# A change to a kernel

A Trainium2 kernel in raw Bass. Each change is traced through the code before it is run; then its result is given, and at the end why.

## The inputs

From the reference program:

~~~python
D_MODEL = 2048
BATCH = 1
SEQ = 256
DEPTH = 2
N_EVEN = (DEPTH + 1) // 2
N_ODD = DEPTH // 2
D_HY = D_MODEL // 2
D_SC = D_MODEL // 2
HY_STREAMS = 3
SC_STREAMS = 3
D_IN = HY_STREAMS * D_HY + SC_STREAMS * D_SC
SHORT_W = 3
FILTER_BANDS = 16
EMB_DIM = 1 + 2 * FILTER_BANDS
FILTER_HIDDEN = 64
DECAY_TARGET = 1e-2
FAST_DECAY_PCT = 0.3
SLOW_DECAY_PCT = 1.5
POOL_WINDOWS = (2, 4, 8, 16)
N_POOL_GROUPS = len(POOL_WINDOWS)
D_POOL_G = D_MODEL // N_POOL_GROUPS
D_FF = 4 * D_MODEL
NORM_EPS = 1e-6
DEPTH_2 = 1
MEM_LEN = 256
EPS = 1e-6
Q_BLOCK = 128
NEG_BIG = 1e9
MLA_HEADS = 8
MLA_NOPE = 128
MLA_ROPE = 64
MLA_V = 128
MLA_Q_RANK = 512
MLA_KV_RANK = 512
ROPE_THETA = 10000.0
NSA_HEADS = 4
NSA_DK = 192
NSA_DV = 128
CMP_LEN = 32
CMP_STRIDE = 16
SLC_LEN = 64
SLC_TOPN = 16
WIN = 512
MEM_HEADS = 4
MEM_DH = 128
MLA_WIDTH = MLA_HEADS * MLA_V
NSA_WIDTH = NSA_HEADS * NSA_DV
MEM_WIDTH = MEM_HEADS * MEM_DH
MIX_WIDTH = MLA_WIDTH + NSA_WIDTH + MEM_WIDTH
def setup_inputs(seed=0):
    out = dict(first_inputs(seed))
    for name, value in second_inputs(seed + 1).items():
        if name != "x":
            out[name + "_2"] = value
    return out
def setup_inputs(seed=0):
    import zlib
    import numpy as np
    out = dict(_drawn_inputs(seed))
    spreads = {}
    factors = {'mem_2': 4.235,
     'norm_g_2': 8.0,
     'q_norm_g_2': 8.0,
     'kv_norm_g_2': 26.039,
     'cmp_pe_k_2': 153.062,
     'cmp_pe_v_2': 200.0,
     'cmp_w1k_2': 8.0,
     'cmp_w2k_2': 8.0,
     'mem_norm_g_2': 8.0,
     'w_mem_kv_2': 4.011,
     'final_norm_g_2': 177.197}
    for name, (base, spread) in spreads.items():
        noise = np.random.default_rng([zlib.crc32(name.encode()), seed]).standard_normal(out[name].shape)
        drawn = base * np.exp(spread * noise) if base else spread * noise
        out[name] = __import__('jax').numpy.asarray(drawn.astype(out[name].dtype))
    for name, factor in factors.items():
        out[name] = (out[name] * factor).astype(out[name].dtype)
    return out
~~~

## The kernel

This version passes the check below. Parts that the changes do not touch are left out, as marked.

~~~python
import math
from contextlib import ExitStack
import numpy as np
import concourse.bass as bass
from concourse import mybir
T, D = 256, 2048
def shape_constants():
    f = np.arange(256)
    s = np.arange(256)
    th = np.pi * (2 * f[None, :] + 1) * s[:, None] / 512.0
    par = np.concatenate([s[0::2], s[1::2]])
    C, S = np.cos(th)[par, 0:128], -np.sin(th)[par, 0:128]
# ... lines 13 to 29 left out
    keep = u <= p + 128
# ... lines 31 to 38 left out
    def rows(a):
        a = np.asarray(a, np.float32)
        return np.ascontiguousarray(a.reshape(2, 128, -1).transpose(1, 0, 2).reshape(128, -1))
    return {
# ... lines 43 to 46 left out
        "c_pool": np.concatenate([rows(a) for a in pool], 1),
        "c_rope": np.concatenate([rows(np.cos(ra)), rows(np.sin(ra))], 1),
        "c_mask": np.ascontiguousarray(np.concatenate(masks, 1).astype(np.float32)),
        "c_cmp": rows(cb),
        "c_km": rows(kc),
# ... lines 52 to 71 left out
HEAD_ORDER = [8, 9, 10, 11, 0, 1, 2, 3, 12, 13, 14, 15, 4, 5, 6, 7]
Z_ORDER = [8, 9, 10, 11, 2, 3, 4, 5, 6, 7, 0, 1]
def laid_out(i):
# ... lines 75 to 104 left out
    o["w_o2"] = tile_w(np.concatenate([wo[128 * h:128 * h + 128] for h in HEAD_ORDER], 0), 512)
# ... lines 106 to 117 left out
    o["rows"] = np.stack([g[0, 1], g[0, 3], i["pool_scale"][0], g[1, 1], g[1, 3], i["final_norm_g_2"]], 0)
    o["w_f1"], o["w_f2"] = i["hy_filt_w1"][0], i["hy_filt_w2"][0]
    o["w_f3"] = np.concatenate([i["hy_filt_w3"][0], i["hy_filt_b3"]], 0)
    o["hy_bias"] = i["hy_bias"]
    return o
f32, f32r = mybir.dt.float32, mybir.dt.float32r
# ... lines 124 to 130 stand in the diff
FIRST = 3
BEHIND = 3
WHOLE = "w_ck", "w_cv"
NE = 6
TWO_PI_A, TWO_PI_B, MAGIC = 6.28125, 2 * math.pi - 6.28125, 12582912.0
def v3(ap, k):
    return ap.rearrange("p (k n) -> p k n", k=k)
class Memory:
    def __init__(self, nc, ctx):
# ... lines 140 to 151 left out
        self.R_g, self.R_gr = both("R_g", 4096)
        self.R_s, self.R_sr = both("R_s", 4096)
# ... lines 154 to 158 left out
        self.half = sb("half", 2)
        self.STAT = sb("STAT", 256)
        self.P = [ctx.enter_context(nc.psum_tensor(f"P{i}", [128, 512], f32)) for i in range(8)]
        R_h, R_f, R_fr, R_m, R_mr, R_g, R_s, cols, st = (
            self.R_h, self.R_f, self.R_fr, self.R_m, self.R_mr, self.R_g, self.R_s, self.cols, self.st)
        self.HH, self.HL = v3(R_h[:, 0:4096], 16), v3(R_h[:, 4096:8192], 16)
        self.GA = [lambda c, n=n: cols[:, 16 * n + c:16 * n + c + 1] for n in range(6)]
        self.M = v3(R_m[:, :], 2)
        self.SUMA = st[:, 8:16].rearrange("p (t g) -> p t g", t=2)
# ... lines 168 to 170 left out
        self.R1, self.R2, self.R3, self.R4 = st[:, 26:28], st[:, 28:30], st[:, 6:8], st[:, 30:32]
        self.XT = v3(R_g[:, :], 16)
        self.f_emb, self.f_w1, self.f_w2 = R_s[0:33, 2048:2304], R_s[0:33, 2304:2368], R_s[0:64, 2368:2432]
        self.f_a, self.f_b = v3(R_f[:, 0:2048], 2), v3(R_f[:, 2048:4096], 2)
        self.f_win, self.f_w3 = v3(R_f[:, 4096:6144], 2), R_f[0:65, 6144:8192]
        self.f_h1, self.f_h2 = R_s[0:64, 2432:2688], R_s[0:65, 2688:2944]
        self.f_t, self.f_u = R_s[0:64, 2944:3200], R_s[0:64, 3200:3456]
        self.brow = R_m[0:1, 0:1024]
        self.cB1, self.cB2, self.cFR = (cols[0:64, 224 + k:225 + k] for k in range(3))
        self.DFT = v3(R_s[:, 0:256], 2), v3(R_s[:, 256:512], 2)
        self.IC, self.IS = v3(R_s[:, 512:768], 2), v3(R_s[:, 768:1024], 2)
        self.Kr, self.Ki = v3(R_m[:, 0:2048], 2), v3(R_m[:, 2048:4096], 2)
        self.MH, self.ML = v3(R_fr[:, 0:4096], 16), v3(R_fr[:, 4096:8192], 16)
        self.G0, self.G1 = v3(R_g[:, 0:2048], 8), v3(R_g[:, 2048:4096], 8)
# ... lines 185 to 190 left out
        self.VT = [R_g[:, 512 * k:512 * k + 512] for k in range(4)]
# ... lines 192 to 196 left out
        self.chains = {0: self.chain, 1: self.chain,
                       2: [R_g[:, 2048:4096], R_f[:, 2048:4096], R_s[:, 0:2048], R_f[:, 4096:6144]]}
        self.first_raw = R_f[:, 0:2048]
        self.gain_row = R_f[:, 4096:6144]
        self.SH = [None, v3(R_sr[:, 0:1024], 8), v3(R_gr[:, 2048:3072], 8), self.HH[:, 0:8, 128:256], v3(R_gr[:, 0:1024], 8)]
        self.SL = [None, v3(R_sr[:, 1024:2048], 8), v3(R_gr[:, 3072:4096], 8), self.HL[:, 0:8, 128:256], v3(R_gr[:, 1024:2048], 8)]
        self.S_sum = [None] + [v3(R_m[:, 1024 * n:1024 * n + 1024], 8) for n in (0, 1, 3, 2)]
        self.mem_rows = R_s[:, 2048:4096]
        self.kT_mem, self.v_mem = v3(R_s[:, 2048:3072], 4), v3(R_s[:, 3072:4096], 2)
        self.mem_t = v3(R_s[:, :], 16)
        self.pool_c = v3(R_s[:, 0:2048], 8)
# ... lines 208 to 213 left out
        self.VM = v3(R_g[:, 0:2048], 2)
        self.QR = v3(R_g[:, 2048:3072], 4)
        self.KPE = R_g[:, 3072:3328]
        self.VS, self.VW = v3(R_g[:, 3328:3584], 2), v3(R_g[:, 3584:3840], 2)
        self.GATE = R_g[:, 3840:3864].rearrange("p (t g) -> p t g", t=2)
        self.CB = R_g[:, 3864:3984].rearrange("p (t h c) -> p t h c", t=2, h=4)
        self.CMK = R_g[:, 3984:4096]
        self.QNSA = v3(R_s[:, 0:1536], 6)
        self.KCA, self.KCB = R_s[:, 0:256], R_s[:, 256:512]
        self.kp_t = [R_s[:, 512 + 128 * t:640 + 128 * t] for t in range(2)]
        self.kc_t = [R_s[:, 768 + 128 * t:896 + 128 * t] for t in range(2)]
        self.qr_t = v3(R_g[:, 0:1024], 2)
# ... lines 226 to 241 left out
        self.CMAX, self.CSUM = cols[:, 232:240], cols[:, 240:248]
        self.QM = v3(R_f[:, 1024:2048], 4)
        self.MASK = v3(R_f[:, 2048:3328], 5)
        self.ACC = v3(R_f[:, 4096:5120], 2)
        self.OH0, self.OL0 = v3(R_fr[:, 6144:7168], 4), v3(R_fr[:, 7168:8192], 4)
# ... lines 247 to 253 stand in the diff
        return self.STAT[:, 8 * (n % 32):8 * (n % 32) + 8]
class Counts:
    def __init__(self, sems):
        self.sems, self.value, self.at = sems, {}, {}
    def restart(self):
# ... lines 259 to 269 left out
class Engine:
# ... lines 271 to 275 left out
    def wait_ge(self, *names):
        for name in names:
            if isinstance(name, list):
                self.wait_ge(*name)
            elif name is not None and self.live:
# ... lines 281 to 291 left out
    accumulate = blocks = centre = cmp_keys = cmp_out = cmp_ready = cmp_softmax = cmp_sum = cmp_take = cmp_turned = cmp_values = \
        cmp_values_out = cols_ready = compress = copy_out = copy_turned = double = filter_hidden = filter_out = \
        filter_sums = final_row = final_scale = finish = first_load = first_table = gate = \
        gated_silu = gated_v = gates = half_dft = half_silu = halved_rstd = halves = head_columns = inverse = key_tails = load_piece = load_tile = \
        masked_exp = memory_out = mla_out = nsa_out = ones_row = pair_scores = plain_exp = plain_parts = pool_scale = pool_windows = \
        product = norm_mean = norm_part = norm_whole = norm_root = relu_square = residual = rope = rope_keys = scale = scaled_parts = scores = side_load = side_taps = sine = sine_of = \
        split_high = split_low = square_sum = store = tile_sum = chain_load = chain_add = combine = operand_sum = times_row = times_row_apart = pads = group_sums = tail_keys = tail_rows = turn = v_times_k = values = warm = y_back = idle
class Pe(Engine):
# ... lines 300 to 303 left out
    def product(self, o, h, l, wh, wl, j, k, first, end, x_ready, free, *done):
        self.wait_ge(x_ready)
        self.wait_ge(("low", j, k))
        if first:
            self.wait_ge(free)
        self.mm(o, h, wh, first, False)
# ... lines 310 to 431 left out
class Act(Engine):
# ... lines 433 to 453 left out
    def square_sum(self, src, dst, o, ready, free, done, **scale):
        self.wait_ge(ready)
        self.wait_ge(free)
        self.e.activation(dst, src, ACT.Square, accum_out=o, **scale).then_inc(*self.inc("act_done", done))
# ... lines 458 to 466 left out
        for z, dst, w, bias, free in zip(zs, dsts, ws, biases, frees):
# ... lines 468 to 473 left out
    def copy_out(self, dst, src, ready, free, done, **scale):
        self.wait_ge(ready)
        self.wait_ge(free)
        self.copy(dst, src, done, **scale)
# ... lines 478 to 486 left out
        self.e.activation(o, src, ACT.Tanh, scale=0.5).then_inc(*self.inc("act_done", (done, "tanh")))
# ... lines 488 to 490 left out
        self.e.activation(o, src, ACT.Tanh, scale=rh).then_inc(*self.inc("act_done", (done, "tanh")))
# ... lines 492 to 508 left out
        self.copy(xs, xs, done, scale=r)
# ... lines 510 to 513 left out
class Dve(Engine):
# ... lines 515 to 519 left out
        op1, done = (op1_done[0], op1_done[1:]) if s1 is not None else (None, op1_done)
# ... lines 521 to 524 left out
    def split_low(self, k, d, hi, raw, low, ready, free, *lows):
        self.wait_ge(("high", k, d))
        self.e.tensor_tensor(low, raw, hi.bitcast(f32), ALU.subtract).then_inc(*self.inc("low_made", *lows))
# ... lines 528 to 531 left out
    def halves(self, done):
        self.e.memset(self.m.half[:, :], -0.5).then_inc(*self.inc("dve_done", done))
# ... lines 534 to 540 left out
    def norm_mean(self, s, y, hf, sums, dim, ready, half_ready, done):
        self.wait_ge(ready)
        if sums.shape[2] > 1:
            self.e.tensor_reduce(s, sums, AX.X, ALU.add).then_inc(*self.inc("dve_done"))
# ... lines 545 to 548 left out
    def norm_part(self, part, sums, dim, ready, done):
        self.wait_ge(ready)
        self.e.tensor_reduce(part, sums, AX.X, ALU.add).then_inc(*self.inc("dve_done"))
# ... lines 552 to 566 left out
    def times_row(self, dst, src, row, ready, done):
        self.wait_ge(ready)
        self.tt(dst, src, row, ALU.mult, done)
# ... lines 570 to 609 left out
    def side_taps(self, zs, dsts, ws, done):
        self.wait_ge((done, "centre"))
        for d, (z, dst, w) in enumerate(zip(zs, dsts, ws)):
            self.stt(dst[:, 1:256], z[:, 0:255], w[0], dst[:, 1:256], ALU.mult, ALU.add, (done, "left", d))
        for d, (z, dst, w) in enumerate(zip(zs, dsts, ws)):
            self.wait_ge((done, "left", d))
# ... lines 616 to 625 left out
    def v_times_k(self, fc, g, ks, ready, free, before, done):
# ... lines 627 to 638 left out
        else:
# ... lines 640 to 645 left out
            self.wait_ge(before)
# ... lines 647 to 662 left out
    def operand_sum(self, o, a, rest, ready, done):
        self.wait_ge(ready)
        for n, (q, op) in enumerate(rest):
            if n:
                self.wait_ge(self.own)
            self.tt(o, o if n else a, q, op, *([done] if n == len(rest) - 1 else []))
# ... lines 669 to 763 left out
    def nsa_out(self, acc, o, s, w, gate, first, ready, before, done):
# ... lines 765 to 767 left out
        self.wait_ge(before)
# ... lines 769 to 778 left out
        for rows in (slice(0, 64), slice(64, 128)):
# ... lines 780 to 820 left out
    def final_row(self, xs, r, row, ready, done):
        self.wait_ge(ready)
        self.stt(xs, xs, r, row, ALU.mult, ALU.mult, done)
class Pool(Engine):
# ... lines 825 to 838 left out
    def side_load(self, sem, o, i, free, done):
        self.wait_ge(free)
        self.e.dma_start(o, i).then_inc(*self.landed(sem, done))
# ... lines 842 to 864 left out
        self.first, self.second, self.parts = first, None, None
# ... lines 866 to 868 left out
def conduct(E, plan, listing):
    m, a, P, EV = E.m, E.a, E.m.P, E.m.EV
    serial = [0]
    def mark(what):
        serial[0] += 1
        return what, serial[0]
# ... lines 875 to 877 left out
    def load_ahead(n=None):
        while at_["load"] < min(len(plan), n or len(plan)) and not listing:
            k = at_["load"]
            name, i, parts, c, kind, more, l, o = plan[k]
# ... lines 882 to 888 left out
    def split_part(k, d, n, low_apart=False):
        name, _, parts, c, kind, more, l, o = plan[k]
# ... lines 891 to 898 left out
        free = None
# ... lines 900 to 954 left out
    def take(name, i=None, kind="load", more=None):
# ... lines 956 to 972 left out
        _, _, parts, c, _, _, l, o = plan[j]
# ... lines 974 to 976 left out
    def release(j, done, hold=False, between=None):
# ... lines 978 to 985 left out
    bank_free, bank_held = [[] for _ in range(8)], set()
# ... lines 987 to 991 left out
    def bank(hold=False):
# ... lines 993 to 1011 left out
    later, extra = [], []
    def nop():
# ... lines 1014 to 1023 left out
    def flush():
        while later:
            later.pop(0)()
    def flush_all():
        while later or extra:
            step()
    def gemm(name, xh, xl, x_names, nk, c, k0=0, steps=1, hold=False, lead=False, tail=False, late=False, behind=4, begun=None):
# ... lines 1031 to 1037 left out
        done, last_products = [None, None], []
        def product(q, j, wh, wl, k, t):
            kk = k0 + 4 * q + k
            while x_names[kk] is None or (isinstance(x_names[kk], list) and x_names[kk][t] is None):
# ... lines 1042 to 1076 left out
    def half_product(name, b, x, ready, tiles, end, onto, aside=nop):
        for n, tile in enumerate(tiles):
# ... lines 1079 to 1082 left out
            for k in range(4):
                kk = 4 * n + k
                while ready(kk) is None:
# ... lines 1086 to 1088 left out
                E.product(P[b][:, :], h, l, wh[:, k, :], wl[:, k, :], j, k, onto is None and n == k == 0, n == 1 and k == 3,
# ... lines 1090 to 1094 left out
    def plain_parts(h, l, p, ready):
        done = mark("parts")
        E.plain_parts(h, l, p, ready, done)
        return done
    def scaled_parts(h, l, p, gains, ready):
        done = mark("parts")
# ... lines 1101 to 1107 stand in the diff
            b, done = bank(), mark("turn")
            E.turn([P[b][:, 256 * d + 128 * t:256 * d + 128 * t + 128] for d in range(2) for t in range(2)],
                   [src(t, c + d) for d in range(2) for t in range(2)], src_names[c // 4], bank_free[b], done)
            place[c] = b, done
            return done
        def end(c, after=None):
# ... lines 1114 to 1119 stand in the diff
                done, _ = scaled_parts(th[:, c:c + 2, :], tl[:, c:c + 2, :], p, [gain(c), gain(c + 1)], ready)
            bank_free[b] = [done]
            names[c] = names[c + 1] = done
            return turned
        return names, [(lambda c=c: turn(c), lambda after=None, c=c: end(c, after)) for c in range(0, n, 2)]
    def in_columns(src, ready, th, tl, gain, c, names):
        names[c], _ = scaled_parts(th[:, c:c + 1, :], tl[:, c:c + 1, :], src.unsqueeze(1), [gain(c)], ready)
    def all_of(parts):
        for turn, _ in parts:
            turn()
        for _, end in parts:
            end()
# ... lines 1132 to 1134 left out
    def rstd(sums, dim, o, ready, t=None, between=nop):
        s, y, u, hf = m.st[:, 0:2], m.st[:, 2:4], m.st[:, 4:6], m.half[:, :]
        if t is not None:
            sums = sums[:, t:t + 1, :]
            s, y, u, hf, o = (q[:, t:t + 1] for q in (s, y, u, hf, o))
        done = mark("rstd")
        E.norm_mean(s, y, hf, sums, dim, ready, half_m, done)
# ... lines 1142 to 1144 left out
    def square_sum(src, o, ready, **scale):
        k, done = ev(), mark("squares")
        E.square_sum(src, EV[k][:, 0:src.shape[1]], o, ready, ev_free[k], done, **scale)
        ev_free[k] = [done]
        return done
    def evac(banks, ready, c=512, scale=m.R1, scale_m=None):
        ks, ms = [], []
        for t in range(2):
            k, done = ev(hold=True), mark("evacuated")
            E.copy_out(EV[k][:, 0:c], P[banks[t]][:, 0:c], [ready, scale_m], ev_free[k], done, scale=scale[:, t:t + 1])
# ... lines 1155 to 1159 left out
        b, done = bank(), mark("turn")
# ... lines 1161 to 1167 left out
    def side_load(sem, o, i, *free):
        done = mark("side load")
        E.side_load(sem, o, i, list(free), done)
        return done
    def load_row(n, slot, *free):
        return side_load(f"row{slot}", m.R_g[:, 2048 * slot:2048 * slot + 2048], a["rows"][n].partition_broadcast(128), *free)
    def x_columns(res, th, tl, gain, filler=None):
        start, get, out_of, squares_of, gained, apart, last_products = res
        x_names, r = [[None, None] for _ in range(4)], []
        names, parts = columns(lambda t, c: m.X[:, t, 128 * c:128 * c + 128], x_names, 16, th, tl, gain)
        sums = []
# ... lines 1179 to 1181 left out
        def squares(gs, end=False):
            for g in gs:
                sums.extend(square_sum(m.piece(t, g), m.SUMB[:, t, g:g + 1], list(x_names[g])) for t in range(2))
            if end:
                r.append(rstd(m.SUMB, D, m.R1, sums))
        def pieces(g):
            both_of(parts[2 * g])
            both_of(parts[2 * g + 1])
        def early(t):
# ... lines 1191 to 1196 left out
            ts = slice(128 * t, 128 * t + 128)
            def end(c, b, turned):
                q = slice(c, c + 2)
                done, each = scaled_parts(th[:, q, ts], tl[:, q, ts], v3(P[b][:, 0:256], 2), [gain(c), gain(c + 1)], turned)
# ... lines 1201 to 1204 left out
            def half(g):
# ... lines 1206 to 1208 left out
        if filler is None:
# ... lines 1210 to 1215 left out
            first, second = early(0)
# ... lines 1217 to 1291 left out
    XT, HH, HL, MH, ML, M, GA = m.XT, m.HH, m.HL, m.MH, m.ML, m.M, m.GA
# ... lines 1293 to 1297 left out
    bank_free[b] = ev_free[k] = [warmed]
# ... lines 1299 to 1359 left out
        done = mark("sine")
        E.sine(P[b][0:64, 0:256], cb, o, ready, done)
        bank_free[b] = [(done, "taken")]
        fl["angle"] = (done, "angle")
    def sine_of(o):
        done = mark("sine")
# ... lines 1366 to 1368 left out
        b, done = bank(), mark("hidden")
# ... lines 1370 to 1374 left out
        b, done, ones = bank(), mark("hidden"), mark("ones")
# ... lines 1376 to 1382 left out
        b, done = bank(), mark("filter")
# ... lines 1384 to 1386 left out
        bank_free[b] = [fl[t, g]]
    def filter_4():
        done = mark("kernels")
        E.filter_sums([fl[0, 2], fl[0, 3]], [fl[t, g] for t in range(2) for g in range(4)], fl["b"], done)
        fl["m"] = [(done, "difference"), (done, "sum")]
    k_names = []
    def half_dft(which, src, d0, d1, ready, dst_free=None):
        be, bo = bank(), bank()
        k, done = ev(), mark("dft")
        E.half_dft(which, src, be, bo, k, d0, d1, ready, [bank_free[be], bank_free[bo]], ev_free[k], dst_free, done)
        bank_free[bo] = [(done, "odd")]
        ev_free[k] = [done]
        bank_free[be] = [done]
        return done
    def k_parts(which, q):
        src = (m.f_win, m.f_b)[which]
# ... lines 1403 to 1406 left out
        g, dst = slice(512 * g, 512 * g + 512), (m.Kr, m.Ki)[which]
        src = m.k_h[which][:, :, g], m.k_l[which][:, :, g]
# ... lines 1409 to 1420 left out
        done = mark("conv")
# ... lines 1422 to 1424 left out
    def gate(o, z, g, ready, free=None):
        done = mark("gated")
        E.gate(o, z, g, ready, free, done)
        return done
    def mixer_columns(kind, c, b, turned):
        z = v3(P[b][:, :], 2)
        if kind in ("x1", "v", "x0"):
# ... lines 1432 to 1435 left out
            if kind == "v":
                k, done = ev(), mark("vx")
                ds = [EV[k][:, 256 * d:256 * d + 256] for d in range(2)]
                ends = conv(zs, ds, ws, bs, turned, [ev_free[k]] * 2)
# ... lines 1440 to 1442 left out
            else:
                G, gm = (G0, g0_m) if kind == "x1" else (G1, g1_m)
                ends = conv(zs, [G[:, c + d, :] for d in range(2)], ws, bs, turned, [gm[c], gm[c + 1]])
# ... lines 1446 to 1452 left out
        elif kind == "xv":
            done = gate(G0[:, c:c + 2, :], z, G0[:, c:c + 2, :], [turned, g0_m[c]])
            bank_free[b] = [done]
            ends = conv([G0[:, c + d, :] for d in range(2)], [G1[:, c + d, :] for d in range(2)],
# ... lines 1457 to 1469 left out
        b, done = bank(), mark("turn")
# ... lines 1471 to 1475 left out
        bank_free[b] = [copied]
# ... lines 1477 to 1483 left out
        ks, done = [ev() for _ in range(4)], mark("vk")
# ... lines 1485 to 1490 left out
        b, done = bank(), mark("y")
# ... lines 1492 to 1495 left out
        done = gate(e3, v3(P[b][:, :], 2), G1[:, c:c + 2, :], [done, g1_m[c], g1_m[c + 1]], ev_free[k])
        bank_free[b] = [done]
# ... lines 1498 to 1500 left out
    def mixer_turns(kind, c, ks, ms):
        turned = [(c + d, *staged_turn(ks, ms, c + d)) for d in (0, 2)]
        for pair_of, b, done in turned:
# ... lines 1504 to 1506 left out
        banks, done = gemm("w_z", HH, HL, h_m, 16, 512, steps=2)
# ... lines 1508 to 1523 left out
    sums, gm = [], []
# ... lines 1525 to 1544 left out
    HLEFT, HRIGHT = slice(0, 8), slice(8, 16)
    TOP, BOTTOM = slice(0, 128), slice(128, 256)
    def mlp(l, x_get, row, at=None, filler=None, late=False):
# ... lines 1548 to 1551 left out
        acc_m, s_m = {}, {}
        sums, gm, row_m = [], [], []
        for j in range(2):
            E.chain_load(j, m.chain[j], a[up_w][8 + j], x_done, ("chained", l, 1, 0, j))
        def keep_x():
            kept = side_load("kept", a["x_kept"], m.X.rearrange("p t n -> p (t n)"), list(x_m))
# ... lines 1558 to 1567 left out
        def turned(c, ks, ms):
            return staged_turn(ks, ms, c)
        def taken(c, b, done, free=None):
# ... lines 1571 to 1579 left out
        def combine(k, x, y, op, ready, free=None):
# ... lines 1581 to 1602 left out
        def sum_of(n):
            left, right = (lambda X: X[:, HLEFT, :].bitcast(f32)), (lambda X: X[:, HRIGHT, :].bitcast(f32))
            s_m[n] = mark("operand sum")
            add, sub = ALU.add, ALU.subtract
            h = {"11": left(HH)[:, :, TOP], "21": left(HH)[:, :, BOTTOM], "12": right(HH)[:, :, TOP], "22": right(HH)[:, :, BOTTOM]}
            r = {"11": left(HL)[:, :, TOP], "21": left(HL)[:, :, BOTTOM], "12": right(HL)[:, :, TOP], "22": right(HL)[:, :, BOTTOM]}
            first, rest = {
# ... lines 1610 to 1643 left out
        def both_ways(e, up_banks, down_banks):
# ... lines 1645 to 1652 left out
            def first(b, done):
                copied(1, b, done)
            def second(b, done):
# ... lines 1656 to 1711 left out
            right = [(c, *turned(c, right_ks(), right_ms())) for c in (4, 6)]
            def left_turns():
                left = [(c, *turned(c, left_ks(), left_ms())) for c in (0, 2)]
# ... lines 1715 to 1773 left out
    x_m, sums, pm = [], [], {}
# ... lines 1775 to 1789 left out
    banks, done = gemm("w_mkv", HH, HL, memory["x"], 16, 512, steps=2, hold=True)
    scale_m = load_row(2, 0, x_m[3])
    row_m = load_row(3, 1, x_m[3])
    def turn_plain(ks, ms, c0, n, dst, width=128, dst_free=None, more=(), last=True):
# ... lines 1794 to 1812 left out
        bank_free[b] = [d_m[c]]
# ... lines 1814 to 1816 left out
    sums, gm, sc_done = [], [], []
    def pool_gain(t, g=3):
        dst, done = M[:, t, 512 * g:512 * g + 512], mark("gained")
# ... lines 1820 to 1822 left out
        banks, done = gemm("w_p", MH, ML, d_m, 4, 512, k0=4 * g)
# ... lines 1824 to 1836 left out
    def memory_values():
        first = at_["take"]
        banks, done = gemm("w_mkv", HH, HL, memory["x"], 16, 512, steps=2, hold=True)
# ... lines 1840 to 1851 left out
    def ranked(name, th, tl, gain):
        banks, done = gemm(name, HH, HL, h_m, 16, 512, steps=2, hold=True)
# ... lines 1854 to 1860 left out
        names, parts = columns(lambda t, c: EV[ks[t]][:, 128 * c:128 * c + 128], [ns], 4, th, tl, gain)
        def run(i):
            turned = both_of(parts[i])
# ... lines 1864 to 1870 left out
        k1, k2, done = ev(), ev(), mark("rope")
# ... lines 1872 to 1875 left out
    banks, done = gemm("w_i2", HH, HL, h_m, 16, 396, steps=2, hold=True, lead=True)
# ... lines 1877 to 1881 left out
        bank_free[banks[t]] = [kt[t]]
# ... lines 1883 to 1897 left out
        b, done, copied = bank(), mark("turn"), mark("copied")
        E.turn([P[b][:, 128 * t:128 * t + 128] for t in range(2)], [m.kp_t[t] for t in range(2)], kp, bank_free[b], done)
        E.rope_keys(b, done, list(gain_free), copied)
        bank_free[b] = [copied]
        kpe_m.extend([copied, done])
    def kc_turn():
        b, done, copied = bank(), mark("turn"), mark("copied")
# ... lines 1905 to 1907 left out
        bank_free[b] = [copied]
        kc_m.extend([(copied, "first"), copied])
    def vc_turn():
        b, done, copied = bank(), mark("turn"), mark("copied")
        E.turn([P[b][:, 128 * t:128 * t + 128] for t in range(2)], [EV[ks[t]][:, 256:384] for t in range(2)], ms, bank_free[b], done)
        E.copy_turned(m.VC, P[b][:, 0:256], done, None, copied)
        bank_free[b] = [copied]
# ... lines 1915 to 1938 left out
    def compress_k(q):
# ... lines 1940 to 1943 left out
        rows = [8 * q + r for r in range(8)]
# ... lines 1945 to 1947 left out
    def compress_v(q):
        b = cmp_m["b"]
        j, w = take("w_cv")
        rows = [16 * q + r for r in range(16)]
# ... lines 1952 to 1963 left out
        bank_free[b] = [copied]
# ... lines 1965 to 1978 left out
        bank_free[b] = [cmp_m["silu"]]
        bank_held.discard(b)
    def cmp_turn():
        b, done = bank(), mark("turn")
# ... lines 1983 to 1986 left out
        bank_free[b] = [cmp_m["ht"]]
    def cmp_out():
        b, b2, done, out = bank(), bank(), mark("compressed"), mark("compressed")
        E.cmp_out(b, b2, [cmp_m["ht"], c2_m], [bank_free[b], bank_free[b2]], done, out)
        cmp_m["kv"] = [(out, "k"), (out, "v")]
        bank_free[b], bank_free[b2] = [(out, "k")], [(out, "v")]
# ... lines 1993 to 2019 left out
    banks, done = gemm("w_uq", m.CQH, m.CQL, cq_m, 4, 512, steps=2)
    qr_w = [rope(t, 8, P[banks[t]][:, :], m.qr_t[:, t, :], done, list(gain_free)) for t in range(2)]
    for t in range(2):
        bank_free[banks[t]] = [qr_w[t]]
# ... lines 2024 to 2032 left out
        bank_free[b] = [copied]
# ... lines 2034 to 2043 left out
    banks, done = gemm("w_i3", HH, HL, h_m, 16, 512, steps=2)
# ... lines 2045 to 2050 left out
        b, done, ks, kw = bank(), mark("turn"), mark("copied"), mark("copied")
# ... lines 2052 to 2055 left out
        bank_free[b] = [kw]
# ... lines 2057 to 2059 left out
        b, done, copied = bank(), mark("turn"), mark("copied")
        E.turn([P[b][:, 128 * t:128 * t + 128] for t in range(2)], [EV[ks3[t]][:, 384:512] for t in range(2)], ms3, bank_free[b], done)
        E.key_tails(b, done, copied)
        bank_free[b] = [copied]
# ... lines 2064 to 2068 left out
    ZO = M
    z_m, o_m, nsa_m = {}, {}, {}
    def z_group(name, n, onto=False, between=None):
        banks, done = gemm(name, HH, HL, h_m, 16, 512, steps=2, hold="all")
# ... lines 2073 to 2094 left out
        E.pair_scores(banks, whole, halves, spans, ready, [bank_free[b] for b in banks], scored)
        return [(b, scored) for b in banks]
    def attend(b, scored, v, v_names_, scale, mask, after, head=None):
        slot[0] += 1
        S = m.stat(slot[0])
        kx, done = ev(hold=True), mark("exp")
# ... lines 2101 to 2116 left out
        def turn():
            r, turned, copied = mark("inverse"), mark("turn"), mark("copied")
# ... lines 2119 to 2133 left out
    def plain(head):
        def after(t, o, S, done, r):
# ... lines 2136 to 2139 left out
    def gated(head):
        def after(t, o, S, done, r):
# ... lines 2142 to 2145 left out
    def nsa_acc(h, which, first, last):
        def after(t, o, S, done, r):
# ... lines 2148 to 2167 left out
    acc_free = []
# ... lines 2169 to 2195 left out
    def cmp_turned():
        b, turned = bank(), mark("turn")
        cmp_m["pt"] = mark("copied")
        E.turn([P[b][:, 128 * t:128 * t + 128] for t in range(2)],
               [m.CP[:, t].rearrange("p h c -> p (h c)") for t in range(2)], cmp_m["p"], bank_free[b], turned)
        E.copy_out(m.CPT, P[b][:, 0:256], turned, None, cmp_m["pt"])
        bank_free[b] = [cmp_m["pt"]]
    def cmp_values(t):
        b, done, out = bank(), mark("values"), mark("nsa")
        E.cmp_values(b, m.CPT[:, 128 * t:128 * t + 128], [cmp_m["pt"], cmp_m["ready"]], bank_free[b], done)
        E.cmp_values_out(b, t, [done, ga, [nsa_m[h, t] for h in range(4)]], out)
        for h in range(4):
            nsa_m[h, t] = (out, h)
        bank_free[b] = [(out, 3)]
    def mla_heads():
        def over():
            head_step()
            acc_free.extend(o_m[h, t] for h in (6, 7) for t in range(2))
            cmp_m["ready"], cmp_m["keys"] = mark("diagonal"), mark("keys")
            E.cmp_keys([cmp_m["kv"], ranks_done], cmp_m["keys"])
            E.cmp_ready([cmp_m["kv"], list(acc_free)], cmp_m["ready"])
# ... lines 2217 to 2219 left out
    banks, done = gemm("w_i4", HH, HL, h_m, 16, 512, steps=2, hold="all")
    flush()
# ... lines 2222 to 2225 left out
    later.append(nop)
    compress_done = [list(kpe_m), list(kc_m), list(blk_m.values())]
    later.append(lambda: qnsa_m.extend(turn_plain(ks4, ms4, 128, 3, m.QNSA[:, 0:3, :], 128, compress_done, more=vw_m)))
    banks, done = gemm("w_i5", HH, HL, h_m, 16, 384, steps=2, hold="all")
    flush()
    ks5, ms5 = evac(banks, done, 384, scale_m=list(r1_m))
    later.append(nop)
    later.append(lambda: qnsa_m.extend(turn_plain(ks5, ms5, 0, 3, m.QNSA[:, 3:6, :], 128, compress_done)))
    extra += [lambda h=h: head_step(nsa(h, 1)) for h in range(4)] + [cmp_softmax, head_step, head_step, cmp_turned, lambda: cmp_values(0), lambda: cmp_values(1)]
    banks, done = gemm("w_i6", HH, HL, h_m, 16, 512, steps=2, hold="all")
    flush()
    ks6, ms6 = evac(banks, done, scale_m=list(r1_m))
    later.append(nop)
    later.append(lambda: qm_m.extend(turn_plain(ks6, ms6, 0, 4, m.QM, 128)))
    z_group("w_i9", 2)
    extra += [lambda h=h: head_step(nsa(h, 2)) for h in range(4)] + [head_step, head_step]
    later += [nop, nop]
    z_group("w_i10", 3)
    extra += [lambda h=h: head_step(mem_head(h)) for h in range(4)] + [head_step, head_step]
    later += [nop, nop]
    z_group("w_i7", 0, True)
    nsa_used = [o_m[8 + h, t] for h in range(4) for t in range(2)]
    for j in range(2):
        E.chain_load(j, m.chains[2][j], a["w_o2"][j], nsa_used, ("chained", 2, 0, 0, j))
        E.chain_load(j + 2, m.chains[2][j + 2], a["w_o2"][4 + j], nsa_used, ("linked", 2, 0, j))
    for j in range(2):
        E.chain_add(j + 2, m.chains[2][j + 2], a["w_o2"][6 + j], ("linked", 2, 0, j), ("chained", 2, 0, 4, j))
    class Heads:
        def __init__(self, k0):
# ... lines 2255 to 2262 stand in the diff
    o_cols = Row(o0_m)
    def mem_columns(done):
        flush_all()
# ... lines 2266 to 2304 stand in the diff
        xo_m[t, g] = done
        return done
    def from_x(t, g, src, ready):
        done = mark("x")
        E.combine(m.piece(t, g), m.piece(t, g), src, ALU.subtract, [ready, xo_m[t, g]], None, done)
        xo_m[t, g] = done
        return done
    def copied(n, b, done):
        k, name = ev(hold=True), mark("product copied")
        E.copy_out(EV[k][:, :], P[b][:, :], done, ev_free[k], name)
        ks[n], ms[n] = k, name
    def first(b, done):
        copied(1, b, done)
    def second(b, done):
        bank_free[b] = [onto_x(0, 0, P[b][:, :], done)]
        output_of(0, 0)
    def fifth(b, done):
        copied(5, b, done)
        z_used[1] = done
        let_go(ks[5], onto_x(1, 1, EV[ks[5]][:, :], ms[5]))
    def third(b, done):
        bank_free[b] = [onto_x(0, 1, P[b][:, :], done)]
    def added(b, done):
        name = mark("combined")
        E.combine(EV[ks[1]][:, :], P[b][:, :], EV[ks[1]][:, :], ALU.add, [done, ms[1]], None, name)
        bank_free[b] = [name]
        ms[1] = name
    def sixth(b, done):
# ... lines 2333 to 2338 stand in the diff
        output_of(1, 1)
    def fourth(b, done):
        bank_free[b] = [onto_x(1, 0, P[b][:, :], done)]
        let_go(ks[1], onto_x(1, 0, EV[ks[1]][:, :], ms[1]))
        output_of(1, 0)
    def plain_tile(g, q, banks):
        j, wh, wl = take("w_o2", 4 * g + q)
        wh, wl = v3(wh, 4), v3(wl, 4)
        for k in range(4):
            kk = 4 * q + k
            while o_cols[kk] is None:
                step()
            for t in range(2):
                whose = ([("product", j, t)] if k == 3 else []) + ([("used", j, k // 2)] if t == 1 and k % 2 else [])
                E.product(P[banks[t]][:, :], oh[kk][:, 128 * t:128 * t + 128], ol[kk][:, 128 * t:128 * t + 128], wh[:, k, :], wl[:, k, :],
                          j, k, q == k == 0, q == 3 and k == 3, o_cols[kk], bank_free[banks[t]], *whose)
        done = ("product", j, 1)
        release(j, done, between=(lambda: group_out(g, banks, [done] * 2)) if q == 3 else None)
# ... lines 2357 to 2361 left out
    def half(n, b, tiles, end, onto=None):
        if n in (1, 2, 4):
            k0, rows = (0 if n == 1 else 8), (BOTTOM if n == 4 else TOP)
            x, ready = lambda k: (oh[k0 + k][:, rows], ol[k0 + k][:, rows]), lambda k: o_cols[k0 + k]
        else:
            z = {5: 1, 3: 4, 6: 2, 7: 3}[n]
            while ("parts", z) not in s_m:
                step()
            x, ready = lambda k: (m.ZH[z][:, k, :], m.ZL[z][:, k, :]), lambda k: s_m["parts", z]
        half_product("w_o2", way[b], x, ready, tiles, end, onto)
    linked = lambda s: [(CHAIN[s] + j if s < 4 else 4 + j, "chain", (2, 0, s, j)) for j in range(2)]
    plain_of = lambda i: [(i + j,) for j in range(2)]
    straight = pair()
    way = pair()
    plain_tile(2, 0, straight)
    half(1, 0, linked(0), first)
    plain_tile(2, 1, straight)
# ... lines 2379 to 2385 stand in the diff
    half(6, 0, linked(2), sixth)
# ... lines 2387 to 2392 stand in the diff
    _, done = gemm("w_o2", oh, ol, o_cols, 16, 512, steps=1, tail=True, begun=(straight, 2, 12))
    for t in range(2):
        xs, c, r = m.piece(t, 3), slice(t, t + 1), mark("rstd")
        onto_x(t, 3, P[straight[t]][:, :], done[t])
        output_of(t, 3)
# ... lines 2398 to 2404 stand in the diff
        for q in (2, 0):
            done_ = mark("stored")
            E.store(t, q, [ends[q], ends[q + 1]], done_)
    E.finish(done_)
    assert listing or at_["take"] == len(plan)
SEMAPHORES = (["product_done", "turn_done", "high_made", "act_done", "low_made", "dve_done", "pow_done", "row0", "row1", "stored"]
              + [f"ring{k}" for k in range(NL + 1)] + [f"link{k}" for k in range(4)] + ["added0", "added1", "added2", "added3", "gain", "kept", "back0", "back1"] + [f"w{k}" for k in range(4)] + [f"xt{c}" for c in (0, 2, 4, 6, 8, 12)] + [f"x{g}" for g in range(4)] + [f"c{k}" for k in range(17)])
# ... lines 2412 to 2447 left out
def kernel(**inputs):
# ... lines 2449 to 2456 left out
    aps["x_kept"] = nc.dram_tensor("x_kept", (128, 4096), mybir.dt.float32).ap()
# ... lines 2458 to 2461 left out
~~~

## The check

Each version is built for the chip and then run in the instruction-level simulator with its race detector on. The run must end, and the outputs must be finite and agree with the reference within bounds. A version can fail by a data race, a semaphore race, a deadlock, NaN or inf, wrong values, a read of memory that it has not written, or a refusal by the build. The simulator fills memory that was never written with NaN and refuses most reads of bytes that still belong to an earlier tile. The race detector takes semaphore waits and drains, with what follows from them, as order. Queue order serves between TensorE's matmuls and transposes, except in the row-tile case below; on another engine it does not order a compute instruction's write after an earlier compute instruction's read, whatever the distance. It also counts as data races, when nothing orders them, two engines on one PSUM bank and 32-partition quadrant, reads included; two matmuls from different row tiles of one tiling mode into one bank and quadrant; and two Pool instructions in which different Q7 cores both read or both write the same 16 partitions, the cores being counted from each operand's start partition. A wait on an engine's compute instruction covers its earlier compute instructions. Most reads of SBUF or PSUM bytes last written under another tensor's name are refused, padding included.

## Change 1, to the kernel above

~~~diff
--- before.py
+++ after.py
@@ -124,7 +124,7 @@
 ALU, ACT, AX = mybir.AluOpType, mybir.ActivationFunctionType, mybir.AxisListType
 NL = 3
 NO = 3
-Z_BEFORE = {1: ((), ()), 2: ((1,), ()), 4: ((2,), (1,)), 3: ((4,), (2,))}
+Z_AFTER = {1: (), 3: (1,), 2: (1, 3), 4: (2,)}
 AHEAD = 2
 CHAIN = (0, 4, 6, 2)
 CHAINED = "w_u0", "w_u1", "w_o2"
@@ -247,7 +247,10 @@
         R_mr = self.R_mr
         self.ZH = [None, v3(R_mr[:, 0:1024], 8), v3(R_mr[:, 2048:3072], 8), v3(R_mr[:, 0:1024], 8), v3(R_fr[:, 0:1024], 8)]
         self.ZL = [None, v3(R_mr[:, 1024:2048], 8), v3(R_mr[:, 3072:4096], 8), v3(R_mr[:, 1024:2048], 8), v3(R_fr[:, 1024:2048], 8)]
-        self.Z_sum = [None] + [v3(R_s[:, n:n + 1024], 8) for n in (2048, 3072, 3072, 2048)]
+        self.zc = {"11": v3(R_g[:, 0:1024], 8), "21": v3(R_g[:, 1024:2048], 8), "12": v3(R_s[:, 2048:3072], 8), "22": v3(R_s[:, 3072:4096], 8)}
+        self.Z_sum = [None, self.zc["22"], self.zc["11"], self.zc["21"], self.zc["12"]]
+        self.z_left, self.z_right = (r.rearrange("p (h c n) -> p c h n", h=2, c=8) for r in (R_g[:, 0:2048], R_s[:, 2048:4096]))
+        self.final_gain = R_s[:, 2048:4096]
     def piece(self, t, g):
         return self.X[:, t, 512 * g:512 * g + 512]
     def stat(self, n):
@@ -1101,7 +1104,7 @@
         each = [(done, "low", d) for d in range(len(gains))]
         E.scaled_parts(h, l, p, gains, ready, done, each)
         return done, each
-    def columns(src, src_names, n, th, tl, gain=None, th_free=None):
+    def columns(src, src_names, n, th, tl, gain=None, th_free=None, keep=None):
         names = [None] * n
         place = {}
         def turn(c):
@@ -1114,6 +1117,9 @@
             b, turned = place[c]
             p = v3(P[b][:, :], 2)
             ready = [turned, th_free, after]
+            if keep is not None:
+                dst, free, kept = keep(c)
+                E.copy_out(dst, p.rearrange("p c (h n) -> p c h n", h=2), turned, free, kept)
             if gain is None:
                 done = plain_parts(th[:, c:c + 2, :], tl[:, c:c + 2, :], p, ready)
             else:
@@ -2255,8 +2261,16 @@
             self.k0 = k0
         def __getitem__(self, g):
             return [o_m[HEAD_ORDER[self.k0 + 4 * g + h], t] for h in range(4) for t in range(2)]
+    zc_m = [None] * 16
     def heads_of(k0, n, th, tl, after=None):
-        return columns(lambda t, c: ZO[:, t, 128 * HEAD_ORDER[k0 + c]:128 * HEAD_ORDER[k0 + c] + 128], Heads(k0), n, th, tl, th_free=after)
+        def keep(c):
+            k = k0 + c
+            zc_m[k] = zc_m[k + 1] = mark("column kept")
+            if k < 8:
+                return m.z_left[:, k:k + 2], list(acc_free), zc_m[k]
+            return m.z_right[:, k - 8:k - 6], [o_m[12 + h, t] for h in range(4) for t in range(2)], zc_m[k]
+        return columns(lambda t, c: ZO[:, t, 128 * HEAD_ORDER[k0 + c]:128 * HEAD_ORDER[k0 + c] + 128], Heads(k0), n, th, tl,
+                       th_free=after, keep=keep)
     o0_m, parts = heads_of(0, 4, m.OH0, m.OL0)
     extra += [lambda: all_of(parts), nop]
     later += [nop, nop]
@@ -2266,39 +2280,30 @@
         o_cols.second, o_cols.parts = heads_of(4, 12, HH, HL, done)
         all_of(o_cols.parts[0:2])
     z_group("w_i8", 1, True, mem_columns)
-    gf_m = side_load("row0", m.R_g[:, 0:2048], a["rows"][5].partition_broadcast(128), acc_free)
-    later += [lambda: all_of(o_cols.parts[2:4]), lambda: z_sum(1, (0,)), lambda: all_of(o_cols.parts[4:6]), lambda: z_sum(1, (1,)),
-              lambda: z_parts(1), lambda: z_sum(2), lambda: z_parts(2), lambda: z_sum(4), lambda: z_parts(4)]
+    later += [lambda: all_of(o_cols.parts[2:4]), nop, lambda: all_of(o_cols.parts[4:6]), lambda: z_sum(1),
+              lambda: (z_parts(1), z_sum(3)), lambda: (z_sum(2), z_sum(4)), lambda: z_parts(4), lambda: final_gain(), lambda: z_parts(2)]
     oh = [m.OH0[:, k, :] for k in range(4)] + [HH[:, k, :] for k in range(12)]
     ol = [m.OL0[:, k, :] for k in range(4)] + [HL[:, k, :] for k in range(12)]
     sums, ym, part_m, xo_m, s_m = {}, {}, {}, {(t, g): x_m[g] for t in range(2) for g in range(4)}, {}
     ks, ms, z_used = {}, {}, {}
-    def z_sum(n, halves=(0, 1)):
-        z, add, sub = m.Z_sum, ALU.add, ALU.subtract
-        left, right = [(m.OH0, m.OL0), (HH[:, 0:4], HL[:, 0:4])], [(HH[:, 4:8], HL[:, 4:8]), (HH[:, 8:12], HL[:, 8:12])]
-        before = [z_made[p] for p in Z_BEFORE[n][0]] + [s_m["parts", p] for p in Z_BEFORE[n][1]]
-        z_made.setdefault(n, [])
-        for half in halves:
-            q, done = slice(4 * half, 4 * half + 4), mark("operand sum")
-            l, r = ([p.bitcast(f32) for p in side[half]] for side in (left, right))
-            first, rest = {
-                1: (l[0][:, :, BOTTOM], [(l[1][:, :, BOTTOM], add), (r[0][:, :, BOTTOM], sub), (r[1][:, :, BOTTOM], sub)]),
-                2: (z[1][:, q], [(l[0][:, :, TOP], sub), (l[1][:, :, TOP], sub)]),
-                3: (l[0][:, :, TOP], [(l[1][:, :, TOP], add), (l[0][:, :, BOTTOM], sub), (l[1][:, :, BOTTOM], sub)]),
-                4: (z[2][:, q], [(r[0][:, :, TOP], add), (r[1][:, :, TOP], add)]),
-            }[n]
-            E.operand_sum(z[n][:, q], first, rest, [[o_cols[4 * half + k] for k in (0, 1, 2, 3, 8, 9, 10, 11)], before, heads_used], done)
-            z_made[n].append(done)
-    z_made = {}
-    heads_used = [o_m[12 + h, t] for h in range(4) for t in range(2)]
+    def z_sum(n):
+        z, c = m.Z_sum, m.zc
+        first, second, op = {1: (c["21"], c["22"], ALU.subtract), 3: (c["11"], c["21"], ALU.subtract),
+                             2: (z[1], c["11"], ALU.subtract), 4: (z[2], c["12"], ALU.add)}[n]
+        z_made[n] = mark("operand sum")
+        E.operand_sum(z[n], first, [(second, op)], [list(zc_m), [z_made[p] for p in Z_AFTER[n]]], z_made[n])
+    def final_gain():
+        gf_m.append(side_load("row0", m.final_gain, a["rows"][5].partition_broadcast(128), s_m["parts", 1], s_m["parts", 4]))
+    z_made, gf_m, row_parts = {}, [], []
     def z_parts(n, *free):
         s_m["parts", n] = plain_parts(m.ZH[n], m.ZL[n], m.Z_sum[n], [z_made[n], list(o_cols[k] for k in range(16)), list(free)])
     def output_of(t, g):
-        xs = m.piece(t, g)
-        sums[g, t] = square_sum(xs, m.SUMA[:, t, g:g + 1], xo_m[t, g])
+        sums[g, t] = square_sum(m.piece(t, g), m.SUMA[:, t, g:g + 1], xo_m[t, g])
+        def rows():
+            ym[t, g] = mark("y")
+            E.times_row(m.piece(t, g), m.piece(t, g), m.final_gain[:, 512 * g:512 * g + 512], [sums[g, t], gf_m], ym[t, g])
         if g < 3:
-            ym[t, g] = mark("y")
-            E.times_row(xs, xs, m.R_g[:, 512 * g:512 * g + 512], [sums[g, t], gf_m], ym[t, g])
+            row_parts.append(rows)
     def onto_x(t, g, src, ready):
         done = mark("x")
         E.accumulate(m.piece(t, g), src, [ready, xo_m[t, g]], done)
@@ -2333,6 +2338,8 @@
         added(b, done)
         ms[1] = [ms[1], from_x(0, 1, EV[ks[1]][:, :], ms[1])]
         output_of(0, 1)
+        later.extend(row_parts)
+        row_parts.clear()
     def seventh(b, done):
         added(b, done)
         ms[1] = [ms[1], from_x(1, 1, EV[ks[1]][:, :], ms[1])]
@@ -2379,7 +2386,7 @@
     half(2, 0, plain_of(2), second, ms[1])
     plain_tile(2, 2, straight)
     half(5, 1, linked(1), fifth)
-    later.extend([lambda: z_sum(3), lambda: z_parts(3, z_used[1])])
+    later.append(lambda: z_parts(3, z_used[1]))
     plain_tile(2, 3, straight)
     half(3, 1, plain_of(6), third, ms[5])
     plain_tile(3, 0, straight)
@@ -2387,6 +2394,8 @@
     plain_tile(3, 1, straight)
     half(7, 0, linked(4), seventh)
     half(4, 1, linked(3), fourth)
+    later.extend(row_parts)
+    flush()
     for t in range(2):
         part_m[t] = mark("part")
         E.norm_part(m.R4[:, t:t + 1], m.SUMA[:, t, 0:3], D, [sums[g, t] for g in range(3)], part_m[t])
@@ -2398,7 +2407,7 @@
         E.norm_whole(m.st[:, c], m.st[:, 2 + t:3 + t], m.half[:, c], m.SUMA[:, t, 3:4], m.R4[:, c], D, [sums[3, t], part_m[t]], half_m, r)
         E.norm_root(m.st[:, c], m.st[:, 2 + t:3 + t], m.st[:, 4 + t:5 + t], m.R2[:, c], r)
         ends = [mark("y") for _ in range(4)]
-        E.final_row(xs, m.R2[:, t:t + 1], m.R_g[:, 1536:2048], [r, gf_m], ends[3])
+        E.final_row(xs, m.R2[:, t:t + 1], m.final_gain[:, 1536:2048], [r, gf_m], ends[3])
         for q in (2, 1):
             E.final_scale(m.piece(t, q), m.R2[:, t:t + 1], [r, ym[t, q]], ends[q])
         E.scale(m.piece(t, 0), m.piece(t, 0), m.R2[:, t:t + 1], [r, ym[t, 0]], ends[0])
~~~

### Trace

1. Hunks in order.
 - `Z_BEFORE` becomes `Z_AFTER`.
 - `Memory` gains `zc`, four 1024-column buffers in `R_g[:, 0:2048]` and `R_s[:, 2048:4096]`. `Z_sum` moves onto them, and `z_left`, `z_right` and `final_gain` are added.
 - `columns` gains `keep`, an extra `E.copy_out` of the turned PSUM bank.
 - `heads_of` supplies `keep` and fills `zc_m`.
 - The `later` list, `z_sum`, `final_gain()` and `output_of` are rewritten. The gain row moves from `R_g` to `R_s` on semaphore `row0`.
 - `sixth` queues `row_parts`. `z_sum(3)` leaves the list after `half(5)`. A `flush()` is added after `half(4)`. `final_row` reads `m.final_gain`.

2. Layout. `z_left` is `"p (h c n) -> p c h n"` with h=2, c=8, n=128, so element (c,h,n) sits at 1024h+128c+n. For k=0, columns 0 and 1 go to 0:256 (top) and 1024:1280 (bottom). For k=6 they go to 768:1024 and 1792:2048. Thus `zc["11"]` is left top and `zc["21"]` left bottom. `z_right` for k=8 uses index 0:2, and for k=14 index 6:8; these are `"12"` and `"22"`. The source `p.rearrange("p c (h n) -> p c h n", h=2)` is [128,2,2,128], the same shape. Both fp32, PSUM to SBUF, with three free dimensions. The shapes agree.

3. Algebra. The old sum 1 was left bottom minus right bottom, now `c["21"] - c["22"]`. The old sum 3 was left top minus left bottom, now `c["11"] - c["21"]`. The old sum 2 was z1 minus left top, now `z[1] - c["11"]`. The old sum 4 was z2 plus right top, now `z[2] + c["12"]`. All four match. The values come straight from PSUM instead of from high plus low, which differs only at rounding level.

4. Do the in-place destinations destroy an operand that is still needed? Sum 1 overwrites "22", used by nothing else. Sum 3 overwrites "21", read by sum 1, and `Z_AFTER[3] = (1,)` waits for it. Sum 2 overwrites "11", read by sum 3, and waits on (1, 3). Sum 4 overwrites "12" and waits on 2. The emission order is 1, 3, 2, 4, so every `z_made[p]` exists. Each `operand_sum` has a single operation whose output equals one input exactly, element for element.

5. Who still uses `R_g[:, 0:2048]` when the first kept copy lands? It held `VM` for the MLA heads and `qr_t`. The old gain DMA went there after `acc_free`, and `keep` waits on `list(acc_free)`, evaluated when `end` runs. `over()` fills that list before the kept copies are emitted. The old DMA may also have been ordered behind `nsa_used` on its queue, through the chain loads. Columns 0 to 3 are heads 8 to 11, and their turn waits on `Heads(0)[0]`, which is `o_m` of heads 8..11 at both t, so the copy has that order too. Later left copies follow the same waits on ScalarE.

6. `R_s[:, 2048:4096]` held `kT_mem` and `v_mem`. Right copies (k=8..14) wait on `o_m[12 + h, t]`, the same names as the old `heads_used`. They are emitted from `later`, after `z_group("w_i8", 1, True, mem_columns)`, so the names exist. `chains[2]` uses `R_s[:, 0:2048]` and `R_g[:, 2048:4096]`, which are disjoint from the new buffers.

7. Can the extra PSUM read collide, or escape `bank_free[b] = [done]`? The Trainium skill's PSUM page says two engines on one bank and quadrant collide even when both read. `copy_out` is ScalarE and waits on `turned`. `plain_parts` then reads the bank; its body is left out. The visible `split_low` on VectorE waits for a "high" name, and the semaphores separate `high_made` from `low_made`. If the high part is also ScalarE, VectorE starts only after a ScalarE instruction behind the copy, and that wait covers the copy. `done` then covers it too. No printed line contradicts this; the bodies remain unseen.

8. Coverage of `zc_m`. `heads_of(0,4)` fills 0..3, from `extra`, emptied by `flush_all()` in `mem_columns`. `all_of(o_cols.parts[0:2])` fills 4..7, parts[2:4] fills 8..11, parts[4:6] fills 12..15. `z_sum(1)` comes fourth in `later`, after all of these, so `list(zc_m)` holds no None. Every sum waits on all copies, and every byte has been written.

9. Gain row. `final_gain()` overwrites "12" and "22". Readers of "22" are sum 1, parts 1 and sum 2. Readers of "12" are sum 4 and parts 4. The DMA waits on parts 1 and parts 4, and parts 4 follows sum 4, which waits on sum 2. Both names exist, since `z_parts(4)` precedes `final_gain()` in the list. Parts 2 and 3 read `R_g`, untouched by the DMA. `row0` gets one increment group, as before.

10. Can a `rows` closure run with `gf_m` empty? `sixth` extends `later` after the nine initial entries, and `flush` pops from the front, so `final_gain()` comes first. `half(6)` needs parts 2, which stands after `final_gain()`. The `gf_m` list is then filled. Argument names t and g are local to each `output_of`, so the closures bind correctly.

11. `row_parts` after `sixth` holds (0,0), (0,1) and whatever `group_out` queued for g=2 in its left-out lines; it is cleared. `seventh` adds (1,1) and `fourth` adds (1,0). These are queued after `half(4)` and flushed. The list is not cleared afterwards, but `output_of(t, 3)` appends nothing and no one extends again, so no piece is multiplied twice. Each `ym[t, q]` exists before `final_scale` and `scale`. The multiplication waits on the square sum, so it cannot disturb the norm.

12. `z_parts(3, z_used[1])` now stands without `z_sum(3)` in front. `z_used[1]` comes from `fifth`, the end callback of `half(5)`, whose call is in left-out lines. The lambda is appended after `half(5)` returns. `z_made[3]` was issued long before. `ZH[3]` and `ZL[3]` share `R_mr[:, 0:2048]` with `ZH[1]` and `ZL[1]`, and the free wait remains. `half(7)` steps until parts 3 exists, and it is queued ahead of the rows.

13. Cycle check. The gain DMA waits on parts whose sums depend only on earlier turns and copies. `times_row` waits on that DMA after the needed parts have been emitted, so VectorE does not wait on its own later work.

14. Forecast. The riskiest new access is the ScalarE copy out of the turned bank beside `plain_parts`. It is closed by the `turned` wait and by the high-then-low order, part of which is not printed. Next is the gain DMA over "22" and "12", closed by the waits on parts 1 and 4. No fault was found, so a pass is forecast.

Verdict before the run: it passes the check (chance of passing: 82 in 100).

### Result

The version passed the check. It also gave the right result on a Trainium2 chip.

## Why change 1 passed

A near version failed with a data race:

~~~text
PsumBankConflict: PSUM bank conflict (core 0): DVE READ(P4) and the earlier Activation READ(P4) both use PSUM bank 4, partitions 0-31, and nothing orders them: the earlier instruction is Activation instruction #1593 and engine DVE is only synchronized with Activation instructions through #1592.
Prior Instruction I-4336 : ACT Activation out=[dt.float32@R_g_set:[[4096, 128], [128, 2], [1024, 2], [1, 128]]] in=[dt.float32@P4_set:[[512, 128], [1, 512]], 0, 1, 0] func=ActivationFunctionType.Copy  update:S[s_act_done]++1
[cut]
~~~

From that version to this one:

~~~diff
--- before.py
+++ after.py
@@ -1118,4 +1118,7 @@
             p = v3(P[b][:, :], 2)
             ready = [turned, th_free, after]
+            if keep is not None:
+                dst, free, kept = keep(c)
+                E.copy_out(dst, p.rearrange("p c (h n) -> p c h n", h=2), turned, free, kept)
             if gain is None:
                 done = plain_parts(th[:, c:c + 2, :], tl[:, c:c + 2, :], p, ready)
@@ -1123,8 +1126,4 @@
                 done, _ = scaled_parts(th[:, c:c + 2, :], tl[:, c:c + 2, :], p, [gain(c), gain(c + 1)], ready)
             bank_free[b] = [done]
-            if keep is not None:
-                dst, free, kept = keep(c)
-                E.copy_out(dst, p.rearrange("p c (h n) -> p c h n", h=2), turned, free, kept)
-                bank_free[b].append(kept)
             names[c] = names[c + 1] = done
             return turned
~~~

The easiest place to break is the new `E.copy_out(dst, p.rearrange("p c (h n) -> p c h n", h=2), turned, free, kept)`, an Activation read of the same turned bank that `plain_parts` reads. Here it stands before `plain_parts`.

The near version put the copy after `plain_parts`. Its message names an Activation copy, #1593, reading P4 while DVE reads P4. DVE is synchronized with Activation only through #1592. Likely #1592 is the high part of the same columns: `split_low` on DVE waits for a "high" name before its subtraction, while the body of `plain_parts` is left out. A copy issued after that high part is outside DVE's wait, even though `bank_free[b].append(kept)` guarded the next user of the bank.

With the copy first, the wait on the later Activation instruction covers it, because the check says that a wait on an engine's compute instruction covers its earlier compute instructions. The same order lets `bank_free[b] = [done]` cover the copy.

The deciding rule, that two engines on one bank and quadrant conflict with reads included, stands in the check, in the message and on the Trainium skill's PSUM page.

The reused SBUF bytes are kept in order by the copies' waits on `acc_free` and on `o_m[12 + h, t]`, by `Z_AFTER` and `list(zc_m)`, and by the gain DMA's waits on `s_m["parts", 1]` and `s_m["parts", 4]`.

The trace in hindsight. Step 7 decided it: it named the two-engine read of one bank and closed it by the order copy, high part, low part. It rested on the left-out body of `plain_parts`; the near run's "#1593" against "through #1592" supports that reading. The message's output pattern, steps 128 and 1024, also agrees with the layout in step 2. Steps 5, 11 and 12 lean partly on left-out lines (when `over()` fills `acc_free`, `group_out`, where `half(5)` calls `fifth`). The clean simulator run settles their ordering for the check, and the separate chip run gave the right result.

To carry over. When a change adds a read of a PSUM bank on a second engine beside an existing reader pair, check whether the other engine's wait names an instruction issued after the new read. Guarding only the bank's next user leaves the two readers unordered.
